# A change to a kernel

A Trainium2 kernel in raw Bass. Each change is traced through the code before it is run; then its result is given, and at the end why.

## The inputs

From the reference program:

~~~python
D_MODEL = 1024
BATCH = 1
SEQ = 512
DEPTH = 2
GRID_W = 64
CTX_LEN = 256
N_MIXERS = 2
N_CONV_LAYERS = (DEPTH + 1) // 2
N_ATTN_LAYERS = DEPTH // 2
CONV_WIDTH = 31
HEAD_DIM = 64
N_HEADS = D_MODEL // HEAD_DIM
N_KV_HEADS = N_HEADS // 4
GQA_GROUP = N_HEADS // N_KV_HEADS
QKV_DIM = (N_HEADS + 2 * N_KV_HEADS) * HEAD_DIM
WINDOW = 128
BLOCK = 128
ROPE_BASE = 10000.0
D_FF = 2816
FFN_CONV_WIDTH = 3
EPS = 1e-6
NEG = -1e30
DEPTH_2 = 1
MEM_LEN = 256
RMS_EPS = 1e-6
F_GROUPS = 8
F_GROUP_DIM = 64
F_WIDTH = F_GROUPS * F_GROUP_DIM
MLA_HEADS = 8
QK_NOPE_DIM = 64
QK_ROPE_DIM = 32
V_HEAD_DIM = 64
Q_LORA_RANK = 384
KV_LORA_RANK = 256
ROPE_THETA = 10000.0
Q_BLOCK = 128
MLA_OUT = MLA_HEADS * V_HEAD_DIM
MIX_WIDTH = F_WIDTH + MLA_OUT
IN_WIDTH = F_WIDTH + Q_LORA_RANK + KV_LORA_RANK + QK_ROPE_DIM
IN_SPLITS = (F_WIDTH, F_WIDTH + Q_LORA_RANK, F_WIDTH + Q_LORA_RANK + KV_LORA_RANK)
MEM_HEADS = 4
MEM_HEAD_DIM = D_MODEL // MEM_HEADS
N_EXPERTS = 16
CAPACITY_FACTOR = 2
def setup_inputs(seed=0):
    out = dict(first_inputs(seed))
    for name, value in second_inputs(seed + 1).items():
        if name != "x":
            out[name + "_2"] = value
    return out
def setup_inputs(seed=0):
    import zlib
    import numpy as np
    out = dict(_drawn_inputs(seed))
    spreads = {}
    factors = {'norm1_g': 3.033,
     'conv_b_pw1': 7.6,
     'conv_b_dw': 4.733,
     'conv_ln_g': 2.764,
     'conv_ln_b': 7.015,
     'conv_b_pw2': 5.133,
     'attn_sink': 64.0,
     'ffn_b_dw': 3.63,
     'g_mix_2': 4.56,
     'g_q_lat_2': 8.0,
     'g_kv_lat_2': 8.0,
     'g_mem_q_2': 8.0,
     'g_mem_kv_2': 8.0,
     'g_ffn_2': 4.058,
     'g_final_2': 8.017}
    for name, (base, spread) in spreads.items():
        noise = np.random.default_rng([zlib.crc32(name.encode()), seed]).standard_normal(out[name].shape)
        drawn = base * np.exp(spread * noise) if base else spread * noise
        out[name] = jnp.asarray(drawn.astype(out[name].dtype))
    for name, factor in factors.items():
        out[name] = (out[name] * factor).astype(out[name].dtype)
    return out
~~~

## The kernel

This version passes the check below. Parts that the changes do not touch are left out, as marked.

~~~python
import math
from contextlib import contextmanager
import numpy as np
import concourse.bass as bass
from concourse import mybir
F32 = mybir.dt.float32
F32R = mybir.dt.float32r
I32 = mybir.dt.int32
ACT = mybir.ActivationFunctionType
ALU = mybir.AluOpType
AX = mybir.AxisListType
P = 128
D = 1024
KD = D // P
# ... lines 15 to 30 left out
RAWS, SPLITS = 4, 2
# ... lines 32 to 36 left out
for _name, _n in (("norm1_0", 16), ("norm2_0", 16), ("norm1_1", 16), ("norm2_1", 16), ("ada_b0", 96), ("ada_b1", 96),
                  ("b_pw1", 16), ("w_dw", 8 * CONV_TAPS), ("b_dw", 8), ("ln_g", 8), ("ln_b", 8), ("b_pw2", 8),
                  ("ffn0", 44 * 4), ("ffn1", 44 * 4), ("sink", HEADS), ("g_mix", 16), ("g_mem", 16), ("g_ffn", 16),
                  ("g_q", 3), ("g_kv", 2), ("cond", 16), ("final_1", 8), ("freq", 1), ("slot", 1), ("final_2", 8)):
# ... lines 41 to 59 left out
class Program:
    def __init__(self, nc, dram):
        self.nc, self.dram = nc, dram
# ... lines 63 to 65 left out
        self.raw_landed = [nc_sem(f"raw_landed{i}") for i in range(RAWS)]
# ... lines 67 to 70 left out
        self.expert_landed = [nc_sem(f"expert_landed{i}") for i in range(RAWS)]
# ... lines 72 to 82 left out
        self.RAW = self.at("RAW", [P, RAWS, SLOT], F32, at)
        at += RAWS * SLOT * 4
# ... lines 85 to 99 left out
        self.PS = nc.alloc_psum_tensor("PS", [P, 4, 1024], F32)
# ... lines 101 to 126 left out
    def prm(self, name, index=0, n=1):
        a = PARAMS[name][0]
        return self.PRM[:, bass.ds(a + index, n)]
# ... lines 130 to 134 left out
        self.prog, self.at_, self.end = prog, (start + 31) // 32 * 32, end
# ... lines 136 to 140 left out
def f32(ap):
    return ap.bitcast(F32)
# ... lines 143 to 153 left out
def ahead(g, i, s, by):
    if isinstance(i, int) and 4 * i + s + by >= g.n:
# ... lines 156 to 159 left out
def load_ahead(prog, sp, g, i, s):
    to, u = ahead(g, i, s, RAWS)
    if to is None:
        return
    slot = (g.base + s) % RAWS
    sp.wait_ge(prog.weights_lo, g.base + 4 * i + s + 1)
    sp.dma_start(prog.RAW[:, slot, 0:to.length], to.src[u]).then_inc(prog.raw_landed[slot], 16)
def split_hi_ahead(prog, act, g, i, s):
    to, _ = ahead(g, i, s, SPLITS)
# ... lines 169 to 171 left out
    act.wait_ge(prog.raw_landed[at % RAWS], 16 * (i + at // RAWS + 1))
    act.wait_ge(prog.unit_done, g.base + 4 * i + s + 1)
    act.activation(prog.WHI[:, at % SPLITS, 0:to.length], prog.RAW[:, at % RAWS, 0:to.length],
                   ACT.Copy).then_inc(prog.weights_hi, 1)
def split_lo_ahead(prog, dve, g, i, s):
    to, _ = ahead(g, i, s, SPLITS)
# ... lines 178 to 182 left out
    dve.tensor_tensor(prog.WLO[:, at % SPLITS, 0:to.length], prog.RAW[:, at % RAWS, 0:to.length],
                      f32(prog.WHI[:, at % SPLITS, 0:to.length]), ALU.subtract).then_inc(prog.weights_lo, 1)
def multiply(prog, pe, g, i, s, xh, xl, segments, psum_free):
    slot = (g.base + s) % SPLITS
    pe.wait_ge(prog.weights_lo, g.base + 4 * i + s + 1)
    pe.wait_ge(psum_free, 4 * i + s + 1)
    last = None
    for k in range(g.k):
        wh = prog.WHI[:, slot, k * P:(k + 1) * P]
        wl = prog.WLO[:, slot, k * P:(k + 1) * P]
# ... lines 193 to 197 left out
def multiply_all(prog, pe, g, xh, xl, segments, psum_free, before, wait=lambda i, s: None):
# ... lines 199 to 208 left out
    for k in range(g.k):
        pe.wait_ge(before.lo, k + 1)
        for s in range(2):
            slot = (g.base + s) % SPLITS
            wh, wl = (w[:, slot, k * P:(k + 1) * P] for w in (prog.WHI, prog.WLO))
# ... lines 214 to 228 left out
def start(prog):
    loaded, consts, silu = prog.sem("loaded"), prog.sem("consts"), prog.sem("silu")
    with prog.block("start") as block:
        @block.sync
        def _(sp):
            sp.dma_start(prog.PRM[:], prog.dram["params"]).then_inc(loaded, 16)
            sp.dma_start(prog.IDENT[:], prog.dram["ident"]).then_inc(loaded, 16)
# ... lines 236 to 245 left out
class Ada:
    def __init__(self, prog, first, end, ring, rows):
        self.prog, self.first, self.rounds = prog, first, (end - first) // 2
        self.ring, self.rows = ring, rows
        self.src = prog.dram["ada"]
# ... lines 251 to 261 left out
    def multiply(self, pe):
        prog, PS = self.prog, self.prog.PS
        pe.nop().then_inc(self.kept, 2)
        with pe.Fori(0, self.rounds) as i:
# ... lines 266 to 274 left out
            for b in range(2):
                pe.wait_ge(self.kept, 2 + 2 * i + b + 1)
                for c in range(4):
                    last = pe.matmul(PS[:, 2, bass.ds(8 * self.first + 16 * i + 8 * b + 2 * c, 2)],
                                     self.rows[0:2, b, c * P:(c + 1) * P], prog.IDENT[0:2, 0:2], start=True, stop=True)
                last.then_inc(self.turned, 1)
    def keep(self, act):
        act.nop().then_inc(self.turned, 2)
        with act.Fori(0, self.rounds) as i:
            for b in range(2):
                act.wait_ge(self.used, 4 * i + 2 * b + 2)
                act.wait_ge(self.turned, 2 * i + b + 1)
                act.activation(self.rows[0:2, b, :], self.prog.PS[0:2, b, 0:512], ACT.Copy).then_inc(self.kept, 1)
    def finish(self, dve, parts, gains):
        prog = self.prog
# ... lines 290 to 304 left out
def condition(prog, first):
    with prog.block("ada") as block:
# ... lines 307 to 309 left out
        def _(sp):
            ada.load(sp)
            sp.dma_start(prog.X[:], prog.dram["xT"]).then_inc(prog.raw_landed_x, 16)
            for u in range(RAWS):
                sp.dma_start(prog.RAW[:, u, 0:first.length], first.src[u]).then_inc(prog.raw_landed[u], 16)
# ... lines 315 to 319 left out
        def _(act):
            ada.keep(act)
            for u in range(SPLITS):
                act.wait_ge(prog.raw_landed[u], 16)
                act.activation(prog.WHI[:, u, 0:first.length], prog.RAW[:, u, 0:first.length],
                               ACT.Copy).then_inc(prog.weights_hi, 1)
        @block.vector
        def _(dve):
            ada.finish(dve, [(0, 0, 2)], [(0, 0)]).wait()
            for u in range(SPLITS):
                dve.wait_ge(prog.weights_hi, u + 1)
                dve.tensor_tensor(prog.WLO[:, u, 0:first.length], prog.RAW[:, u, 0:first.length],
                                  f32(prog.WHI[:, u, 0:first.length]), ALU.subtract).then_inc(prog.weights_lo, 1)
class Norm:
    def __init__(self, prog, gain, shift, segments):
        self.prog, self.gain, self.shift, self.segments = prog, gain, shift, segments
# ... lines 336 to 343 left out
        self.rstd_done, self.normed, self.full = prog.sem("rstd"), prog.sem("normed"), prog.sem("full")
        self.hi, self.lo = prog.sem("hi"), prog.sem("lo")
    def on_scalar(self, act):
# ... lines 347 to 352 left out
        for k in range(KD):
# ... lines 354 to 359 left out
            ins.then_inc(self.full, 1)
            act.wait_ge(self.full, k + 1)
# ... lines 362 to 368 left out
    def on_vector(self, dve):
# ... lines 370 to 372 left out
        for k in range(KD + 1):
            if k < KD:
                if k >= 2:
                    dve.wait_ge(self.full, k - 1)
# ... lines 377 to 393 left out
def gated_projection(prog, g, before):
    with prog.block("pw1") as block:
        before = before()
# ... lines 397 to 401 left out
        psum_free, sigmoid, gated, padded = prog.sem("psum_free"), prog.sem("sigmoid"), prog.sem("gated"), prog.sem("pad")
# ... lines 403 to 407 left out
        def _(act):
            before.on_scalar(act)
            prog.use_table_of(act, ACT.Sigmoid)
            def step(i, s):
# ... lines 412 to 415 left out
                act.wait_ge(gated, 2 * i + s // 2 + 1)
# ... lines 417 to 420 left out
        def _(dve):
            dve.nop().then_inc(gated, 2)
# ... lines 423 to 425 left out
            def step(i, s):
# ... lines 427 to 433 left out
                ins.then_inc(gated, 1)
            taps = Steps(dve, tap_done, CONV_TAPS)
            def round_with_taps(i):
                taps.round(i - 1)
                for s in range(4):
                    step(i, s)
                    for tap in range(8 * s, min(8 * s + 8, CONV_TAPS)):
                        if tap == 0:
                            dve.wait_ge(gated, 2 + 2 * i - 1)
# ... lines 443 to 450 left out
        def _(pe):
            def wait(i, s):
                if s % 2 == 0:
                    pe.wait_ge(gated, 2 * i + s // 2 + 1)
            before.on_tensor(pe)
            pe.nop().then_inc(psum_free, g.n)
            multiply_all(prog, pe, g, prog.XNH, prog.XNL, lambda u: BOTH, psum_free, before, wait)
def conv_tap(prog, dve, steps, chunk, tap, others=0, cols=(0, CLEN)):
# ... lines 459 to 466 left out
def depthwise(prog):
    with prog.block("conv") as block:
        ring = prog.at("ADAW_2", [P, ADA_RING, 4 * 512], F32, prog.small_end + 2 * 24576 - 8192)
        rows = prog.region(prog.tmp, prog.top).take("ADAR", [2, 2, 512])
        ada = Ada(prog, 4, 2 * ADA_SLICES, ring, rows)
# ... lines 472 to 494 left out
class LayerNormSilu:
    def __init__(self, prog):
        self.prog = prog
        reg = prog.region(prog.tmp, prog.top)
        self.tmp = reg.take("TMP", [P, 2, TOK])
        self.full = reg.take("FULL", [P, 2, TOK])
# ... lines 501 to 505 left out
        self.normed, self.act_full = prog.sem("normed"), prog.sem("full")
        self.hi, self.lo = prog.sem("hi"), prog.sem("lo")
    def on_scalar(self, act):
# ... lines 509 to 517 left out
        for k in range(KD):
# ... lines 519 to 521 left out
            act.activation(self.full[:, k % 2, :], self.tmp[:, k % 2, :], ACT.Silu, bias=self.prog.prm("ln_b", k),
                           scale=self.prog.prm("ln_g", k)).then_inc(self.act_full, 1)
            act.wait_ge(self.act_full, k + 1)
            act.activation(self.prog.XNH[:, k, :], self.full[:, k % 2, :], ACT.Copy).then_inc(self.hi, 1)
# ... lines 526 to 535 left out
    def on_vector(self, dve):
# ... lines 537 to 544 left out
        for k in range(KD + 1):
# ... lines 546 to 551 left out
            if k >= 1:
                dve.wait_ge(self.hi, k)
                dve.tensor_tensor(self.prog.XNL[:, k - 1, :], self.full[:, (k - 1) % 2, :], f32(self.prog.XNH[:, k - 1, :]),
                                  ALU.subtract).then_inc(self.lo, 1)
def project(prog, g, xh, xl, segments, gate=None, bias=None, before=None):
    with prog.block(g.name) as block:
        before = before and before()
# ... lines 559 to 601 left out
        def _(pe):
            if before is not None:
                before.on_tensor(pe)
            pe.nop().then_inc(psum_free, 4)
            multiply_all(prog, pe, g, xh, xl, lambda u: segments, psum_free, before)
def ffn_up(prog, g, layer, group, segments, before=None):
    tok = segments[-1][1]
    with prog.block("up") as block:
        before = before and before()
# ... lines 611 to 640 left out
        def _(dve):
            dve.nop().then_inc(y_free, 2)
            dve.nop().then_inc(psum_free, 4)
# ... lines 644 to 670 left out
def collect(prog, g, segments_of, dest_of, loads=(), before=None):
    with prog.block(g.name) as block:
        before = before and before()
# ... lines 674 to 698 left out
        def _(pe):
            if before is not None:
                before.on_tensor(pe)
            pe.nop().then_inc(psum_free, 4)
            multiply_all(prog, pe, g, prog.XNH, prog.XNL, segments_of, psum_free, before)
def window_qkv(prog, g, before):
# ... lines 705 to 708 left out
    prog.VT = reg.take("VT", [P, TOK // P, KV_HEADS * HEAD_DIM])
    prog.AXIAL = reg.take("AXIAL", [P, 2, LAT])
    prog.MASKS = reg.take("MASKS", [P, 2, BLOCK])
    prog.ROT = reg.take("ROT", [P, P])
    def kind(u):
        return u if isinstance(u, int) and u >= KD else 0
# ... lines 715 to 718 left out
    collect(prog, g, lambda u: BOTH if kind(u) else LATENT, dest, [(prog.AXIAL[:], prog.dram["axial"]), (prog.MASKS[:], prog.dram["masks"]), (prog.ROT[:], prog.dram["rot_head"])], before)
def window_rope(prog):
    with prog.block("rope") as block:
        reg = prog.region(prog.attn.at_, prog.top)
        part = reg.take("PART", [P, 2, LAT])
# ... lines 724 to 762 left out
def window_attention(prog):
    with prog.block("attn") as block:
# ... lines 765 to 773 left out
        PS = prog.PS
# ... lines 775 to 788 left out
        def _(pool):
            def body(p, t, buf):
                pool.wait_ge(attended, t + 1)
                for half in range(2):
                    rows = slice(64 * half, 64 * half + 64)
                    ins = pool.tensor_copy(QS[rows, buf, half, :], prog.QT[rows, t, :])
# ... lines 795 to 799 left out
        def _(pe):
            pe.nop().then_inc(attended, 2)
            pe.nop().then_inc(exped, 2)
            pe.nop().then_inc(copied, 1)
            pe.nop().then_inc(out_free, 1)
            pe.nop().then_inc(turned, 2)
# ... lines 806 to 907 left out
def rescale(prog, gain, out=None):
    with prog.block("final") as block:
# ... lines 910 to 916 left out
        def _(sp):
            if out is None:
                sp.dma_start(prog.X[:, :, LAT:TOK], prog.dram["memT"]).then_inc(loaded, 16)
# ... lines 920 to 951 left out
EXPERTS, CAPACITY = 16, 64
TWO_PI = (6.28125, 0.0019350051879882812, float(2 * np.pi - 6.28125 - 0.0019350051879882812))
SIN_LIMIT = 3.1415925
def mixing_input(prog, g, before):
    reg = prog.mix = prog.region(prog.arena, prog.top)
    UT = prog.UT = reg.take("UT", [P, g.n, LAT])
    prog.KRR = reg.take("KRR", [P, LAT])
    prog.COS = reg.take("COS", [P, LAT])
    prog.SIN = reg.take("SIN", [P, LAT])
    prog.ROT_ROPE = reg.take("ROTROPE", [P, QK])
    prog.mix_end = reg.at_
    prog.POS = reg.take("POS", [P, LAT], I32)
    prog.GROUP_DFT = reg.take("GROUPDFT", [P, 2, P])
    prog.WF = reg.take("WF", [P, 4, P])
    prog.DFT = reg.take("DFT", [P, LAT // P, 2, LAT])
    prog.fourier_at = reg.at_
    collect(prog, g, lambda u: LATENT, lambda u: UT[:, u, :], loads=[
        (prog.ROT_ROPE[0:QK, :], prog.dram["rot_rope"]), (prog.POS[0:QK, :], prog.dram["positions"]),
        (prog.GROUP_DFT[:], prog.dram["group_dft"]), (prog.WF[:], prog.dram["w_fourier"]),
        (prog.DFT[:], prog.dram["dft"])], before=before)
# ... lines 972 to 976 left out
        PS = prog.PS
# ... lines 978 to 1018 left out
def latents(prog):
    with prog.block("latents") as block:
# ... lines 1021 to 1028 left out
        U, PS = prog.UT, prog.PS
        squared, summed, root, done = prog.sem("squared"), prog.sem("summed"), prog.sem("root"), prog.sem("done")
# ... lines 1031 to 1052 left out
        def _(dve):
            step = Steps(dve, done)
# ... lines 1055 to 1080 left out
def latent_attention(prog):
    with prog.block("mla") as block:
# ... lines 1083 to 1095 left out
        U, PS = prog.UT, prog.PS
# ... lines 1097 to 1103 left out
        def two(slot):
            return PS[r, slot, :].rearrange("p (h t) -> p h t", h=2)
        @block.sync
        def _(sp):
            sp.dma_start(W[:], prog.dram["mla"][0]).then_inc(w_landed, 16)
            with sp.Fori(1, PAIRS) as p:
                sp.wait_ge(v_made, p)
                sp.dma_start(W[:], prog.dram["mla"][p]).then_inc(w_landed, 16)
# ... lines 1112 to 1119 left out
        def _(pe):
            pe.nop().then_inc(exped, 2)
            pe.nop().then_inc(copied, 1)
            pe.nop().then_inc(out_free, 1)
            pe.nop().then_inc(turned, 2)
# ... lines 1125 to 1178 left out
        def _(dve):
            steps = Steps(dve, step, 2 * UNITS)
            dve.nop().then_inc(roped, 1)
# ... lines 1182 to 1237 left out
def memory_attention(prog):
    with prog.block("mem") as block:
# ... lines 1240 to 1246 left out
        PS = prog.PS
# ... lines 1248 to 1259 left out
        def _(pe):
            pe.nop().then_inc(attended, 1)
            pe.nop().then_inc(exped, 2)
            pe.nop().then_inc(copied, 1)
            pe.nop().then_inc(out_free, 1)
            pe.nop().then_inc(turned, 2)
# ... lines 1266 to 1357 left out
    prog.memory_at = reg.at_
# ... lines 1359 to 1362 left out
class Moe:
    def __init__(self, prog):
        at = prog.small_end + 24576
        self.XS = prog.at("XS", [P, EXPERTS, KD, P], F32R, at)
        at += EXPERTS * KD * P * 4
        self.RAW = prog.at("RAWM", [P, RAWS, HALF_K * 512], F32, at)
        at += RAWS * HALF_K * 512 * 4
        self.WHI = prog.at("WHIM", [P, 2 * SPLITS, HALF_K * 256], F32R, at)
        self.S = prog.at("SLOTS", [P, LAT // P, EXPERTS * CAPACITY], F32R, at)
# ... lines 1372 to 1375 left out
def router(prog):
    moe = prog.moe = Moe(prog)
    with prog.block("router") as block:
# ... lines 1379 to 1382 left out
        prog.SLOT_T = reg.take("SLOTT", [P, NT, EXPERTS])
        prog.IOTA = reg.take("IOTA", [P, CAPACITY])
# ... lines 1385 to 1388 left out
        L, stats = reg.take("L", [P, NT, EXPERTS]), reg.take("STATS", [P, 2, NT])
# ... lines 1390 to 1393 left out
        exped, probs, rows, rows_kept = (prog.sem(n) for n in ("exped", "probs", "rows", "rows_kept"))
        turned, hT_kept, slots, slot_turned, stored = (prog.sem(n) for n in ("turned", "ht", "slots", "sturned", "stored"))
        logitsT, logits_kept = prog.sem("logitsT"), prog.sem("logits_kept")
        PS, E = prog.PS, slice(0, EXPERTS)
        halves = [(x, t, h) for t in range(NT) for x in range(2) for h in range(2)]
        @block.sync
        def _(sp):
            sp.dma_start(R[:], prog.dram["router"]).then_inc(loaded, 16)
            sp.dma_start(prog.IOTA[:], prog.dram["iota"]).then_inc(loaded, 16)
            for j in range(RAWS):
                sp.dma_start(moe.RAW[:, j, :], prog.dram["experts"][j]).then_inc(prog.expert_landed[j], 16)
            sp.wait_ge(slots, 1)
            sp.dma_start(prog.dram["rows"], ROW[E, :, :]).then_inc(stored, 16)
            sp.wait_ge(stored, 16)
        @block.tensor
        def _(pe):
# ... lines 1410 to 1416 left out
            for t in range(NT):
                last = pe.transpose(PS[:, 0, t * EXPERTS:(t + 1) * EXPERTS], LT[E, t * P:(t + 1) * P], prog.IDENT[E, E])
# ... lines 1419 to 1422 left out
            last.then_inc(rows, 1)
# ... lines 1424 to 1433 left out
            for t in range(NT):
                last = pe.transpose(PS[:, 0, t * EXPERTS:(t + 1) * EXPERTS], ROW[E, 0, t * P:(t + 1) * P],
# ... lines 1436 to 1438 left out
        def _(act):
# ... lines 1440 to 1445 left out
            act.wait_ge(rows, 1)
# ... lines 1447 to 1452 left out
            act.activation(prog.SLOT_T[:].rearrange("p a b -> p (a b)"), PS[:, 0, 0:NT * EXPERTS], ACT.Copy)
        @block.vector
        def _(dve):
# ... lines 1456 to 1463 left out
            pl = PS[:, 0, 0:NT * EXPERTS].rearrange("p (t e) -> p t e", e=EXPERTS)
            wide = lambda s: s.unsqueeze(2).to_broadcast([P, NT, EXPERTS])
            then(dve.reduce_max(stats[:, 0, :], pl, AX.X))
            then(dve.tensor_tensor(L[:], pl, wide(stats[:, 0, :]), ALU.subtract))
            dve.wait_ge(exped, 1)
            then(dve.reduce_sum(stats[:, 0, :], L[:], AX.X))
            then(dve.reciprocal(stats[:, 1, :], stats[:, 0, :]))
            dve.tensor_tensor(L[:], L[:], wide(stats[:, 1, :]), ALU.mult).then_inc(probs, 1)
            dve.wait_ge(rows_kept, 1)
            then(dve.tensor_copy(WORK[E, :], ROW[E, 1, :]))
            for _ in range(CAPACITY // 8):
                then(dve.max(TOP[E, :], WORK[E, :]))
                then(dve.match_replace(WORK[E, :], TOP[E, :], WORK[E, :], -1.0))
            then(dve.tensor_scalar(SEL[E, :], WORK[E, :], 0.0, None, ALU.is_lt))
            then(dve.tensor_tensor_scan(RANK[E, :], SEL[E, :], ZERO[E, :], 0.0, ALU.add, ALU.add))
            dve.tensor_tensor(ROW[E, 0, :], RANK[E, :], SEL[E, :], ALU.mult).then_inc(slots, 1)
def gather(prog):
    moe = prog.moe
    with prog.block("gather") as block:
        NT = LAT // P
        hot, gathered = prog.sem("hot"), prog.sem("gathered")
        kept = [prog.sem("kept_by_act"), prog.sem("kept_by_dve")]
        work = [(k, x) for k in range(KD) for x in range(2)]
        @block.vector
        def _(dve):
            for t in range(NT):
                dve.tensor_tensor(moe.S[:, t, :].rearrange("p (e s) -> p e s", s=CAPACITY),
                                  prog.IOTA[:].unsqueeze(1).to_broadcast([P, EXPERTS, CAPACITY]),
                                  prog.SLOT_T[:, t, :].unsqueeze(2).to_broadcast([P, EXPERTS, CAPACITY]),
                                  ALU.is_equal).then_inc(hot, 1)
            for n, (k, x) in enumerate(work):
                if n % 2 == 1:
                    dve.wait_ge(gathered, n + 1)
                    dve.tensor_copy(moe.XS[:, :, k, x * 64:(x + 1) * 64],
                                    prog.PS[:, n % 4, :].rearrange("p (e s) -> p e s", s=CAPACITY)).then_inc(kept[1], 1)
        @block.scalar
        def _(act):
            for n, (k, x) in enumerate(work):
                if n % 2 == 0:
                    act.wait_ge(gathered, n + 1)
                    act.activation(moe.XS[:, :, k, x * 64:(x + 1) * 64],
                                   prog.PS[:, n % 4, :].rearrange("p (e s) -> p e s", s=CAPACITY), ACT.Copy).then_inc(kept[0], 1)
        @block.tensor
        def _(pe):
            for n, (k, x) in enumerate(work):
                if n >= 4:
                    pe.wait_ge(kept[n % 2], n // 2 - 1)
                src = (prog.HTH, prog.HTL)[x]
                for t in range(NT):
                    if n == 0:
                        pe.wait_ge(hot, t + 1)
                    for half in range(2):
                        last = pe.matmul(prog.PS[:, n % 4, half * 512:(half + 1) * 512], src[:, t, k * P:(k + 1) * P],
                                         moe.S[:, t, half * 512:(half + 1) * 512], start=(t == 0), stop=(t == NT - 1))
                last.then_inc(gathered, 1)
def experts(prog):
    moe = prog.moe
    with prog.block("moe") as block:
        reg = prog.region(moe.scratch, prog.top)
        ROWS = reg.take("ROWS", [P, 2, LAT])
        XU, XG = reg.take("XU", [P, KD, P], F32R), reg.take("XG", [P, KD, P], F32R)
        HT = reg.take("HT", [P, KD, P], F32R)
        HS = reg.take("HS", [P, KD, CAPACITY])
        SIL = reg.take("SIL", [P, KD, CAPACITY])
        A, B = reg.take("A", [P, D]), reg.take("B", [P, D])
        YH, YL = reg.take("YH", [P, D], F32R), reg.take("YL", [P, D], F32R)
        ST = reg.take("ST", [P, LAT], F32R)
        prod = reg.take("PROD", [P, LAT])
        gate = reg.take("GATE", [P, 2])
        SUM2 = reg.take("SUM2", [P, P])
        RAW, WHI, WLO, XS, PS, X = moe.RAW, moe.WHI, moe.WLO, moe.XS, prog.PS, prog.X
        w_hi, w_lo, done = prog.sem("w_hi"), prog.sem("w_lo"), prog.sem("done")
        u_staged, g_staged = prog.sem("u_staged"), prog.sem("g_staged")
        rows_landed, hot, gated = prog.sem("rows_landed"), prog.sem("hot"), prog.sem("gated")
        a_kept, b_kept, a_turned, b_turned = (prog.sem(n) for n in ("a_kept", "b_kept", "a_turned", "b_turned"))
        silu, hidden, h_hi, h_lo, y_hi, y_lo = (prog.sem(n) for n in ("silu", "hidden", "h_hi", "h_lo", "y_hi", "y_lo"))
        scattered, added, consts, zeroed = prog.sem("scattered"), prog.sem("added"), prog.sem("consts"), prog.sem("zeroed")
        PART = 8
        ROUND, last_e = 3 * PART, EXPERTS - 1
        RING = 2 * SPLITS
        A_SLOT, B_SLOT, A_TURNED, B_TURNED, Y_SLOT = 0, 1, 2, 3, 3
        QUARTERS = (1, 2, 1, 2)
        def rounds(eng, body):
# ... lines 1547 to 1554 stand in the diff
        def _(sp):
            sp.dma_start(SUM2[:], prog.dram["sum2"]).then_inc(consts, 16)
            def load_rows(e):
                sp.dma_start(ROWS[:], prog.dram["rows"][e].partition_broadcast(P)).then_inc(rows_landed, 16)
            def load(unit, j):
                sp.wait_ge(w_lo, 2 * unit + 2 * j + 2)
                sp.dma_start(RAW[:, j % RAWS, :], prog.dram["experts"][unit + j + RAWS]).then_inc(prog.expert_landed[j % RAWS], 16)
            load_rows(0)
            for j in range(PART // 2):
                load(0, j)
            def body(e, start, n):
                for j in range(n // 2):
# ... lines 1567 to 1571 stand in the diff
                        load_rows(e + 1)
            rounds(sp, body)
        @block.gpsimd
        def _(pool):
            pool.tensor_copy(XG[:], XS[:, 0, :, :]).then_inc(g_staged, 1)
            pool.tensor_copy(XU[:], XS[:, 0, :, :]).then_inc(u_staged, 1)
            pool.wait_ge(done, PART)
            pool.tensor_copy(XG[:], XS[:, 1, :, :]).then_inc(g_staged, 1)
            with pool.Fori(0, EXPERTS - 2) as e:
                pool.wait_ge(done, ROUND * e + 2 * PART)
                pool.tensor_copy(XU[:], XS[:, e + 1, :, :]).then_inc(u_staged, 1)
                pool.wait_ge(done, ROUND * e + 3 * PART)
                pool.tensor_copy(XG[:], XS[:, e + 2, :, :]).then_inc(g_staged, 1)
            pool.wait_ge(done, ROUND * (EXPERTS - 2) + 2 * PART)
            pool.tensor_copy(XU[:], XS[:, EXPERTS - 1, :, :]).then_inc(u_staged, 1)
        @block.tensor
        def _(pe):
            def half_unit(start, h, x, slot):
                part = h % PART
                out_half, k0 = part // 4, 2 * (part % 4)
                pe.wait_ge(w_lo, start + h + 1)
                for k in range(2):
                    for n, w in enumerate((WHI, WLO)):
                        last = pe.matmul(PS[:, slot, out_half * 512:(out_half + 1) * 512], x[:, k0 + k, :],
                                         w[:, h % RING, k * 512:(k + 1) * 512], start=(k0 + k == 0 and n == 0),
                                         stop=(k0 + k == KD - 1 and n == 1))
                last.then_inc(done, 1)
            def turn(x, slot, ready, quarter):
                for k in (2 * quarter, 2 * quarter + 1):
                    last = pe.matmul(PS[:, slot, k * P:(k + 1) * P], x[:, k * P:(k + 1) * P], SUM2[:], start=True, stop=True)
                last.then_inc(ready, 1)
            def turn_b(e, quarter):
                if quarter == 0:
                    pe.wait_ge(b_kept, e + 1)
                    pe.wait_ge(y_lo, e + 1)
                turn(B, B_TURNED, b_turned, quarter)
            def scatter(e, quarter):
                if quarter == 0:
                    pe.wait_ge(hot, e + 1)
                    pe.wait_ge(y_lo, e + 1)
                if quarter >= 2:
                    pe.wait_ge(added, 4 * e + quarter)
                for k in range(2):
                    for n, y in enumerate((YH, YL)):
                        last = pe.matmul(PS[:, QUARTERS[quarter], k * 512:(k + 1) * 512],
                                         y[:, (2 * quarter + k) * P:(2 * quarter + k + 1) * P], ST[:], start=(n == 0), stop=(n == 1))
                last.then_inc(scattered, 1)
            def body(e, start, n):
                pe.wait_ge(u_staged, e + 1)
                pe.wait_ge(added, 4 * e + 1)
                for h in range(n):
                    if n == ROUND and h == PART:
                        pe.wait_ge(g_staged, e + 2)
                    if h == n - PART:
                        pe.wait_ge(h_lo, e + 1)
                    if h < PART:
                        half_unit(start, h, XU, B_SLOT)
                    elif h < n - PART:
# ... lines 1630 to 1641 stand in the diff
                    if h in scatter_at(n):
                        pe.wait_ge(silu, e + 1)
                        scatter(e, scatter_at(n).index(h))
            pe.wait_ge(consts, 16)
            pe.wait_ge(zeroed, 3)
            pe.nop().then_inc(added, 1)
            pe.wait_ge(g_staged, 1)
            for h in range(PART):
                half_unit(0, h, XG, A_SLOT)
            rounds(pe, body)
            pe.wait_ge(added, 4 * EXPERTS + 1)
            for quarter in range(4):
                scatter(EXPERTS, quarter)
        @block.scalar
        def _(act):
            def split(units_before, start, h):
                j = h // 2
                act.wait_ge(prog.expert_landed[j % RAWS], 16 * (units_before + j // RAWS) + 16)
                if not (isinstance(start, int) and start == 0 and h < RING):
                    act.wait_ge(done, start + h - RING + 1)
                act.activation(WHI[:, h % RING, :], RAW[:, j % RAWS, h % 2 * 1024:h % 2 * 1024 + 1024], ACT.Copy).then_inc(w_hi, 1)
            def body(e, start, n):
                full = n == ROUND
                for h in range(n):
                    if not over(e, h + RING):
                        split(1 + 3 * e, start, h + RING)
                    if h == 7:
                        act.wait_ge(done, start + PART)
                        act.activation(B[:], PS[:, B_SLOT, :], ACT.Copy).then_inc(b_kept, 1)
# ... lines 1671 to 1677 stand in the diff
                        act.wait_ge(done, start + 2 * PART)
                        act.activation(A[:], PS[:, A_SLOT, :], ACT.Copy).then_inc(a_kept, 1)
                act.wait_ge(done, start + n)
                act.wait_ge(gated, e + 1)
                act.activation(YH[:], PS[:, Y_SLOT, :], ACT.Copy, scale=gate[:, 0:1]).then_inc(y_hi, 1)
            act.wait_ge(zeroed, 1)
            for y in (YH, YL):
                act.activation(y[:].rearrange("p (a b) -> p a b", a=2), prod[:].unsqueeze(1).to_broadcast([P, 2, LAT]),
                               ACT.Copy).then_inc(zeroed, 1)
            for h in range(RING):
                split(0, 0, h)
            for h in range(PART):
                split(0, 0, h + RING)
            act.wait_ge(done, PART)
            act.activation(A[:], PS[:, A_SLOT, :], ACT.Copy).then_inc(a_kept, 1)
            prog.use_table_of(act, ACT.Silu)
            rounds(act, body)
        @block.vector
        def _(dve):
            def split(start, h):
                j = h // 2
                dve.wait_ge(w_hi, start + h + 1)
                if not (isinstance(start, int) and start == 0 and h < RING):
                    dve.wait_ge(done, start + h - RING + 1)
                dve.tensor_tensor(WLO[:, h % RING, :], RAW[:, j % RAWS, h % 2 * 1024:h % 2 * 1024 + 1024],
                                  f32(WHI[:, h % RING, :]), ALU.subtract).then_inc(w_lo, 1)
            def add(e, quarter):
                dve.wait_ge(scattered, 4 * e + quarter + 1)
                dve.tensor_tensor(X[:, 2 * quarter:2 * quarter + 2, 0:LAT],
                                  PS[:, QUARTERS[quarter], :].rearrange("p (k t) -> p k t", k=2),
                                  X[:, 2 * quarter:2 * quarter + 2, 0:LAT], ALU.add).then_inc(added, 1)
            def body(e, start, n):
                full = n == ROUND
                for h in range(n):
                    if not over(e, h + RING):
                        split(start, h + RING)
                    if h - 1 in scatter_at(n):
                        add(e, scatter_at(n).index(h - 1))
                    if h == (11 if full else 7):
                        dve.wait_ge(b_turned, 4 * e + 4)
                        dve.wait_ge(silu, e + 1)
                        dve.tensor_tensor(HS[:], PS[:, B_TURNED, :].rearrange("p (k s) -> p k s", s=P)[:, :, 0:CAPACITY],
                                          SIL[:], ALU.mult).then_inc(hidden, 1)
# ... lines 1721 to 1727 stand in the diff
                        dve.tensor_tensor_reduce(prod[:], f32(ST[:]), ROWS[:, 1, :], 1.0, 0.0, ALU.mult, ALU.add,
                                                 gate[:, 0:1]).then_inc(gated, 1)
                dve.wait_ge(y_hi, e + 1)
                dve.scalar_tensor_tensor(YL[:], PS[:, Y_SLOT, :], gate[:, 0:1], f32(YH[:]), ALU.mult, ALU.subtract).then_inc(y_lo, 1)
            dve.memset(prod[:], 0.0).then_inc(zeroed, 1)
            dve.wait_ge(zeroed, 3)
            dve.tensor_copy(ST[:], prod[:]).then_inc(hot, 1)
            dve.nop().then_inc(y_lo, 1)
            for h in range(RING):
                split(0, h)
            for h in range(PART):
                split(0, h + RING)
            rounds(dve, body)
            for quarter in range(4):
                add(EXPERTS, quarter)
def build(nc, dram, out, until=None, dump=()):
    prog = Program(nc, dram)
    gemms = {n: Gemm(n, dram[n], k) for n, k in GEMMS}
    order = list(gemms.values())
    for a, b in zip(order, order[1:]):
        b.base, a.next = a.base + a.n, b
    def mod(layer, section):
        m = prog.MOD[layer]
        return lambda u, t: m[:, bass.ds(8 * section + u, 1), t]
    def shift(layer, section):
        return prog.MOD[layer][:, 8 * section:8 * section + 8, :]
    stages = []
    add = lambda name, f: stages.append((name, f))
    add("start", lambda: start(prog))
    add("ada", lambda: condition(prog, order[0]))
    normed = lambda *a: lambda: Norm(prog, *a)
    add("pw1", lambda: gated_projection(prog, gemms["pw1"], normed(prog.GAIN[0][0], shift(0, 0), BOTH)))
    add("conv", lambda: depthwise(prog))
    add("pw2", lambda: project(prog, gemms["pw2"], prog.XNH, prog.XNL, BOTH, mod(0, 2),
                               lambda u, t: prog.G1B[:, bass.ds(u, 1), t],
                               before=lambda: LayerNormSilu(prog)))
    for grp in range(2):
        add(f"up0{grp}", lambda grp=grp: ffn_up(prog, gemms[f"up0{grp}"], 0, grp, BOTH,
                                                  None if grp else normed(prog.GAIN[0][1], shift(0, 3), BOTH)))
        add(f"down0{grp}", lambda grp=grp: project(prog, gemms[f"down0{grp}"], prog.HH, prog.HL, BOTH, mod(0, 5)))
    add("qkv", lambda: window_qkv(prog, gemms["qkv"], normed(prog.GAIN[1][0], shift(1, 0), BOTH)))
    add("rope", lambda: window_rope(prog))
    add("attn", lambda: window_attention(prog))
    add("wo", lambda: project(prog, gemms["wo"], prog.XNH, prog.XNL, LATENT, mod(1, 2)))
    for grp in range(2):
        add(f"up1{grp}", lambda grp=grp: ffn_up(prog, gemms[f"up1{grp}"], 1, grp, LATENT,
                                                  None if grp else normed(prog.GAIN[1][1], shift(1, 3), LATENT)))
        add(f"down1{grp}", lambda grp=grp: project(prog, gemms[f"down1{grp}"], prog.HH, prog.HL, LATENT, mod(1, 5)))
    add("final_1", lambda: rescale(prog, prog.prm("final_1", 0, 8)))
    add("w_in", lambda: mixing_input(prog, gemms["w_in"], normed(prog.prm3("g_mix", 2), None, LATENT)))
    add("fourier", lambda: fourier(prog))
    add("latents", lambda: latents(prog))
    add("mla", lambda: latent_attention(prog))
    add("w_out", lambda: project(prog, gemms["w_out"], prog.XNH, prog.XNL, LATENT))
    add("mem_in", lambda: memory_inputs(prog, gemms, normed(prog.prm3("g_mem", 2), None, BOTH)))
    add("mem_attn", lambda: memory_attention(prog))
    add("mem_o", lambda: project(prog, gemms["mem_o"], prog.XNH, prog.XNL, LATENT))
    add("norm_moe", lambda: norm(prog, prog.prm3("g_ffn", 2), None, LATENT))
    add("router", lambda: router(prog))
    add("gather", lambda: gather(prog))
    add("moe", lambda: experts(prog))
    add("end", lambda: rescale(prog, prog.prm("final_2", 0, 8), out))
    for name, f in stages:
        f()
        if name == until:
            break
    if dump:
        dumped = prog.sem("dumped")
        with nc.Block("dump") as block:
            @block.sync
            def _(sp):
                for get, to in dump:
                    sp.dma_start(to, get(prog)).then_inc(dumped, 16)
                sp.wait_ge(dumped, 16 * len(dump))
SCRATCH = {"rows": (EXPERTS, 2, LAT)}
GEMMS = [("pw1", 8), ("pw2", 8), ("up00", 8), ("down00", HID), ("up01", 8), ("down01", HID), ("qkv", 8), ("wo", 8),
         ("up10", 8), ("down10", HID), ("up11", 8), ("down11", HID), ("w_in", 8), ("w_out", 8), ("memq", 8), ("memk", 8), ("memv", 8),
         ("mem_o", 8)]
def units(w):
    k, m = w.shape
# ... lines 1808 to 1835 left out
def layouts(x, c, ctx, c_ctx, ada_w, ada_b, norm1_g, norm2_g, final_g, conv_w_pw1, conv_b_pw1, conv_w_dw, conv_b_dw,
# ... lines 1837 to 1879 left out
    turn = np.outer(n, n) % LAT * (2 * np.pi / LAT)
    dft = np.stack([np.cos(turn), -np.sin(turn)], axis=1) / np.sqrt(LAT)
    a["dft"] = dft.reshape(LAT // P, P, 2, LAT).transpose(1, 0, 2, 3).astype(np.float32)
    turn = np.outer(n[:64], n[:64]) % 64 * (2 * np.pi / 64)
    a["group_dft"] = np.stack([np.kron(np.eye(2), np.cos(turn)), np.kron(np.eye(2), np.sin(turn))], axis=1).astype(np.float32) / 8
# ... lines 1885 to 1897 left out
    a["router"][:, :, :EXPERTS] = w_router_2[0].reshape(KD, P, EXPERTS).transpose(1, 0, 2)
# ... lines 1899 to 1901 left out
    w = w.reshape(EXPERTS, 3, 2, HALF_K, P, 2, 512).transpose(0, 1, 5, 2, 4, 3, 6).reshape(EXPERTS, 3, 4, P, HALF_K * 512)
    order = [(0, 0)]
    for e in range(EXPERTS):
        order += [(e, 1), (e + 1, 0), (e, 2)] if e + 1 < EXPERTS else [(e, 1), (e, 2)]
# ... lines 1906 to 1911 left out
    prm["slot"] = (np.arange(P) % CAPACITY + 1.0)[:, None]
# ... lines 1913 to 1919 left out
def kernel(**inputs):
# ... lines 1921 to 1924 left out
    dram = {n: nc.dram_tensor(n, a.shape, mybir.dt.from_np(a.dtype), kind="ExternalInput").ap() for n, a in arrays.items()}
    for n, shape in SCRATCH.items():
        dram[n] = nc.dram_tensor(n, shape, F32, kind="Internal").ap()
    out = nc.dram_tensor("out", (P, KD, LAT), F32, kind="ExternalOutput").ap()
    build(nc, dram, out)
    r = _run(nc, [arrays], core_ids=[0]).results[0]["out"]
    return np.ascontiguousarray(r.transpose(2, 1, 0).reshape(1, LAT, D))
~~~

## The check

Each version is built for the chip and then run in the instruction-level simulator with its race detector on. The run must end, and the outputs must be finite and agree with the reference within bounds. A version can fail by a data race, a semaphore race, a deadlock, NaN or inf, wrong values, a read of memory that it has not written, or a refusal by the build. The simulator fills memory that was never written with NaN and refuses most reads of bytes that still belong to an earlier tile. The race detector takes semaphore waits and drains, with what follows from them, as order. Queue order serves between TensorE's matmuls and transposes, except in the row-tile case below; on another engine it does not order a compute instruction's write after an earlier compute instruction's read, whatever the distance. It also counts as data races, when nothing orders them, two engines on one PSUM bank and 32-partition quadrant, reads included; two matmuls from different row tiles of one tiling mode into one bank and quadrant; and two Pool instructions in which different Q7 cores both read or both write the same 16 partitions, the cores being counted from each operand's start partition. A wait on an engine's compute instruction covers its earlier compute instructions. Most reads of SBUF or PSUM bytes last written under another tensor's name are refused, padding included.

## Change 1, to the kernel above

~~~diff
--- before.py
+++ after.py
@@ -1547,8 +1547,13 @@
             with eng.Fori(0, last_e) as e:
                 body(e, PART + ROUND * e, ROUND)
             body(last_e, PART + ROUND * last_e, 2 * PART)
+        PLAIN = (17, 19, 21, 22)
+        TURN_A, TURN_B = (0, 2, 4, 6), (8, 9, 10, 11)
         def scatter_at(n):
-            return (13, 15, 17, 19) if n == ROUND else (8, 9, 10, 11)
+            return (14, 16, 18, 20) if n == ROUND else (8, 9, 10, 11)
+        def plain(start, h):
+            h = h % ROUND
+            return h in PLAIN and not isinstance(start, int)
         def over(e, h):
             return isinstance(e, int) and e == last_e and h >= 2 * PART
         @block.sync
@@ -1566,6 +1571,8 @@
                 for j in range(n // 2):
                     if over(e, 2 * (j + RAWS)):
                         continue
+                    if plain(start, 2 * j) or plain(start, 2 * j + 1):
+                        sp.wait_ge(done, start + 2 * j + 2)
                     load(PART // 2 + ROUND // 2 * e, j)
                     if j == ROUND // 2 - 1:
                         sp.wait_ge(gated, e + 1)
@@ -1591,6 +1598,11 @@
                 out_half, k0 = part // 4, 2 * (part % 4)
                 pe.wait_ge(w_lo, start + h + 1)
                 for k in range(2):
+                    if plain(start, h):
+                        last = pe.matmul(PS[:, slot, out_half * 512:(out_half + 1) * 512], f32(x[:, k0 + k, :]),
+                                         RAW[:, h // 2 % RAWS, h % 2 * 1024 + k * 512:h % 2 * 1024 + (k + 1) * 512],
+                                         start=(k0 + k == 0), stop=(k0 + k == KD - 1))
+                        continue
                     for n, w in enumerate((WHI, WLO)):
                         last = pe.matmul(PS[:, slot, out_half * 512:(out_half + 1) * 512], x[:, k0 + k, :],
                                          w[:, h % RING, k * 512:(k + 1) * 512], start=(k0 + k == 0 and n == 0),
@@ -1630,12 +1642,12 @@
                         half_unit(start, h, XG, A_SLOT)
                     else:
                         half_unit(start, h, HT, Y_SLOT)
-                    if h in (0, 2, 4, 6):
+                    if h in TURN_A:
                         if h == 0:
                             pe.wait_ge(a_kept, e + 1)
-                        turn(A, A_TURNED, a_turned, h // 2)
-                    if n == ROUND and PART <= h < PART + 4:
-                        turn_b(e, h - PART)
+                        turn(A, A_TURNED, a_turned, TURN_A.index(h))
+                    if n == ROUND and h in TURN_B:
+                        turn_b(e, TURN_B.index(h))
                     if n != ROUND and h == PART - 1:
                         for quarter in range(4):
                             turn_b(e, quarter)
@@ -1659,6 +1671,9 @@
                 act.wait_ge(prog.expert_landed[j % RAWS], 16 * (units_before + j // RAWS) + 16)
                 if not (isinstance(start, int) and start == 0 and h < RING):
                     act.wait_ge(done, start + h - RING + 1)
+                if plain(start, h):
+                    act.nop().then_inc(w_hi, 1)
+                    return
                 act.activation(WHI[:, h % RING, :], RAW[:, j % RAWS, h % 2 * 1024:h % 2 * 1024 + 1024], ACT.Copy).then_inc(w_hi, 1)
             def body(e, start, n):
                 full = n == ROUND
@@ -1671,7 +1686,7 @@
                         act.wait_ge(a_turned, 4 * e + 4)
                         act.activation(SIL[:], PS[:, A_TURNED, :].rearrange("p (k s) -> p k s", s=P)[:, :, 0:CAPACITY],
                                        ACT.Silu).then_inc(silu, 1)
-                    if h == (11 if full else 7):
+                    if h == (12 if full else 7):
                         act.wait_ge(hidden, e + 1)
                         act.activation(HT[:, :, 0:CAPACITY], HS[:], ACT.Copy).then_inc(h_hi, 1)
                     if full and h == 15:
@@ -1699,6 +1714,9 @@
                 dve.wait_ge(w_hi, start + h + 1)
                 if not (isinstance(start, int) and start == 0 and h < RING):
                     dve.wait_ge(done, start + h - RING + 1)
+                if plain(start, h):
+                    dve.nop().then_inc(w_lo, 1)
+                    return
                 dve.tensor_tensor(WLO[:, h % RING, :], RAW[:, j % RAWS, h % 2 * 1024:h % 2 * 1024 + 1024],
                                   f32(WHI[:, h % RING, :]), ALU.subtract).then_inc(w_lo, 1)
             def add(e, quarter):
@@ -1721,7 +1739,7 @@
                     if h == (12 if full else 7):
                         dve.wait_ge(h_hi, e + 1)
                         dve.tensor_tensor(HT[:, :, CAPACITY:P], HS[:], f32(HT[:, :, 0:CAPACITY]), ALU.subtract).then_inc(h_lo, 1)
-                    if h == scatter_at(n)[3] + 2:
+                    if h == min(scatter_at(n)[3] + 2, n - 1):
                         dve.wait_ge(rows_landed, 16 * e + 16)
                         dve.tensor_scalar(ST[:], ROWS[:, 0, :], prog.prm("slot"), None, ALU.is_equal).then_inc(hot, 1)
                         dve.wait_ge(hot, e + 2)
~~~

### Trace

1. Hunks in order.
 - Constants: `PLAIN = (17, 19, 21, 22)`, `TURN_A` and `TURN_B`; `scatter_at` for a full round moves from (13,15,17,19) to (14,16,18,20); new predicate `plain`.
 - sp: extra `sp.wait_ge(done, start + 2*j + 2)` before some loads of RAW.
 - pe `half_unit`: plain halves run one fp32 matmul per k straight from RAW.
 - pe turns: indexed by tuple.
 - act `split`: nop on w_hi for plain halves. The HT high copy moves from h 11 to h 12.
 - dve `split`: nop on w_lo. The ST step sits at `min(scatter_at(n)[3] + 2, n - 1)`.

2. Do all engines agree on which halves are plain? Splits run four ahead: inside the Fori, h+RING runs 4..27, and 24..27 reduce mod 24 to 0..3, which are not plain. Halves 4..11 of the opening and 0..3 of round 0 use start 0, an int, so they are not plain. The last body has start 8+24*15, an int, in sp, pe, act and dve alike. Its halves 0..3 are split from the last Fori trip and are not plain either. Every half has one treatment on every engine.

3. Slots and layout. Start is 8+24e, so RAW slot is (h//2)%4 in every round: h=17 gives 0, 19 gives 1, 21 gives 2, 22 gives 3. The split reads RAW columns h%2*1024 onward and the old matmul took k*512 inside that. The new operand `h % 2 * 1024 + k * 512` names the same weights, with a top bound of 2048 (HALF_K*512; the split already reads up to there).

4. Accumulation flags. Parts of 17, 19, 21, 22 are 1, 3, 5, 6. Starts belong to k0+k==0, part 0 (h=16) for half 0. For out_half 1, part is 4..7 and k0 is again 0 at part 4 (h=20), also not plain. Part 3 at k=1 has k0+k=7, so the plain matmul sets stop. Part 7 is not plain and closes with n==1. Each group keeps one start and one stop in Y_SLOT.

5. Operand rules. `f32(x[:, k0 + k, :])` is HT bitcast to F32, 128 columns; RAW is F32, 512 columns, one bank of output. Both operands are fp32, as in `turn` with A and SUM2. HT holds hi in columns 0..63 and lo in 64..127, so the unsplit product keeps the meaning, with weight precision at least that of hi plus lo. Legal and numerically sound.

6. Has RAW landed before pe reads it? For h=17: act waits `expert_landed[0]`, then the nop increments w_hi; dve waits `w_hi, start + 18`, then its nop increments w_lo; pe waits `w_lo, start + 18`. The chain reaches the DMA.

7. Is RAW overwritten while pe reads? The old guard w_lo no longer implies a finished reader. For j=8 sp waits done start+18, j=9 start+20, j=10 start+22, j=11 start+24. Each is the count after both halves 2j and 2j+1. Half 16 also has act and dve readers: w_lo start+18 plus pe's use cover them. Closed by `sp.wait_ge(done, start + 2 * j + 2)`.

8. Can those later loads deadlock? Load 8 feeds halves 24,25, split at act iteration 20, and needs pe half 17, whose split is at iteration 13. Load 9 feeds 26,27 at iteration 22 and needs half 19. Load 11 feeds next-round halves 6,7 and needs half 23, which was split at iteration 19. Then sp waits gated e+1, from dve iteration 22; that needs split(26), hence load 9, already issued. No cycle.

9. Can a nop's increment overtake a running split? Act iteration 14 copies half 18 with w_hi, iteration 15 gives a nop for 19; dve is alike. The Trainium skill's PSUM page says a sequencer nop can increment while an earlier engine instruction is in flight, so on silicon `w_lo >= start+19` might be met by the nop of 19 with WLO of 18 unfinished. For the check, a wait on an engine's compute instruction covers its earlier compute instructions, and the two increments come from one in-order stream, as consecutive splits do. The detector would have to treat nops apart to flag it. This remains open as the main risk, not a shown fault.

10. Ring reuse of WHI/WLO. Writing half 20 (slot 0) waits done start+17, so half 16 has been consumed. Half 21 is not written. Half 1 of the next round (h=25, slot 1) waits done start+22. No overwrite before use.

11. HT move. Act iteration 12: split(16) needs done start+13, then hidden e+1 from dve iteration 11, which needs b_turned after pe h=11. Dve iteration 12 waits w_hi of 16 (issued by act before the HT copy), then h_hi. Pe at h=16 waits h_lo; halves 13..15 were split by iteration 11. HT's earlier readers (last round, halves 16..23) are done before done start+13. Live and ordered.

12. Scatter move. Quarters at h=14,16,18,20 use slots 1,2,1,2; dve adds at iterations 15,17,19,21.
 - Quarter 2 waits added 4e+2: dve iteration 15 needs split(19), gated by done start+16, which precedes h=18.
 - Quarter 3 waits added 4e+3: iteration 17 needs done start+18, before h=20.
 - Slot 1 was copied out before turn_b by the b_kept wait; slot 2 by the silu wait.
 - The next body waits added 4(e+1)+1, all adds; iteration 21 needs done start+22, which pe reaches.

13. ST. At iteration 22 it follows add(e,3) at iteration 21, which waited scattered 4e+4, so pe has finished reading ST. In the last round min(13, 15) is 13, as before. Gate, prod and ROWS keep their waits; act's YH write waits gated, after quarter 3. Y_SLOT (slot 3) is written from h=16 after h_lo, so after dve's read of B_TURNED. The act lines fixing where silu stands are partly left out, but it is unchanged and needs only turns 0..6.

14. Weighing. No deadlock, bank conflict or wrong operand was found. The riskiest new access is pe's direct read of RAW, closed against the DMA by sp's added done wait and against landing by the nop chain. The leftover doubt is the nop increments mixed with engine increments on w_hi and w_lo. The forecast is a pass.

Verdict before the run: it passes the check (chance of passing: 80 in 100).

### Result

The version failed with a semaphore race.

~~~text
SemaphoreRace: Activation (I-18084) increments semaphore 152:w_hi_31 from 25 to 26 and is not ordered after DVE (I-18318)'s wait for it >= 25, which can be met by Activation (I-18075) (incremented it to 25) and also by this update: on hardware the wait may pass after either.
~~~

## Trying a fix

Step 9. Activation's 25 to 26 is half 17's `act.nop()` in round 0 (start 8); the DVE wait for 25 belongs to half 16. Each nop must wait out its own engine's earlier increments, on w_hi and likewise w_lo, at the nop, where every consumer benefits.

~~~diff
--- before.py
+++ after.py
@@ -1673,4 +1673,5 @@
                     act.wait_ge(done, start + h - RING + 1)
                 if plain(start, h):
+                    act.wait_ge(w_hi, start + h)
                     act.nop().then_inc(w_hi, 1)
                     return
@@ -1716,4 +1717,5 @@
                     dve.wait_ge(done, start + h - RING + 1)
                 if plain(start, h):
+                    dve.wait_ge(w_lo, start + h)
                     dve.nop().then_inc(w_lo, 1)
                     return
~~~

Before half h, `start + h` increments have been issued by the same engine, so each wait ends and none depends on a later instruction. The nop is then ordered after the increments any earlier wait counts, for halves 16, 18 and 20 as well as the adjacent pair 21 and 22. No memory is added. The remaining risk is a later fault hidden by this one, such as in the direct reads of RAW; the traced waits there appear to hold. Chance of passing: 86 in 100.

The patched version passed the check.

The run confirms that ordering each nop behind its own engine's earlier increments clears the fault; the patched version was not run on a chip. It cures it and keeps the plain halves. What it gives up is running ahead: before each nop, ACT or DVE now waits out its previous split. The `w_lo` hunk was not tested alone, and the added wait at half 22 is likely spare, since half 21's nop has already waited.

## Why change 1 failed

The deciding rule is in the Trainium skill's PSUM page: a nop runs on the sequencer, which waits only for earlier instructions to be dispatched, so its increment is no completion signal. Before the change every `w_hi` increment rode on an `activation` and every split's `w_lo` increment on a `tensor_tensor`, so each engine's counts rose as its splits completed.

The chip could be harmed too: DVE could subtract a partly written WHI and leave a wrong WLO for PE.

The trace in hindsight. Step 9 met the cause and stated the right rule. It then discounted it, though leaving it open as a risk, with "a wait on an engine's compute instruction covers its earlier compute instructions" and "one in-order stream, as consecutive splits do". A nop is not an engine instruction, and queue order is not completion order. Step 9 listed only half 18 against the nop of 19; the first pair is 16 and 17. Listing the waits before `act.nop()` (`hidden`, `expert_landed[0]`, `done`) would have shown none that depends on the copy of half 16.

Step 6's conclusion holds: the nop chain carries landing of the DMA, since each sequencer waits first. Step 7's conclusion for half 16 does hold: PE waits on `h_lo` before that half, and DVE increments `h_lo` from an engine instruction after its split of half 16, so `done` covers DVE's read of RAW. Step 13 says that the ACT lines fixing where `silu` stands are partly left out; the listing and the diff together print them all, and they put it under `if h == 7`. Step 14 named the doubt and still forecast a pass. The surviving `dve.nop().then_inc(y_lo, 1)` is different: no earlier `y_lo` increment is pending when it fires.

To carry over. When a `nop` carries a counted increment among those of engine instructions, check for every wait with a lower threshold that the nop is ordered after that wait or after the increments that it counts. If neither holds, the nop can meet the lower threshold early.
